# Handover of the extra tokens' expert weights, and the interleaving of the last gate batches with the u blocks on the tensor, vector and scalar engines

A Trainium2 kernel in raw Bass, reviewed for correctness before it was run.

## The reference

~~~python
import jax, jax.numpy as jnp
from jax import lax
import numpy as np
D_MODEL = 1024
BATCH = 1
SEQ = 512
DEPTH = 1
N_META = 16
BLOCK = 128
N_PAD = BLOCK - N_META
HG_HEADS = 4
HG_DK = 128
HG_DV = 128
HG_WIDTH = HG_HEADS * HG_DK
AT_QHEADS = 8
AT_KVHEADS = 2
AT_GROUP = AT_QHEADS // AT_KVHEADS
AT_HDIM = 64
AT_WIDTH = AT_QHEADS * AT_HDIM
AT_KV_WIDTH = AT_KVHEADS * AT_HDIM
WINDOW = 128
IN_COLS = 4 * HG_WIDTH + AT_WIDTH + 2 * AT_KV_WIDTH + 2 * D_MODEL
PK_HEADS = 8
N_KEYS = 128
N_EXPERTS = N_KEYS * N_KEYS
D_QUERY = 256
D_HALF = D_QUERY // 2
TOPK = 16
TOK_BLOCK = 256
EPS = 1e-6
kernel_name = "hybrid_hgrn2_swa_sink_peer_block"
def _rmsnorm(x, g):
    xf = x.astype(jnp.float32)
    y = xf * lax.rsqrt(jnp.mean(xf * xf, axis=-1, keepdims=True) + EPS)
    return (y * g.astype(jnp.float32)).astype(x.dtype)
def _hgrn2(q, f_logit, v, lb):
    B, L = q.shape[:2]
    lb = lb.reshape(HG_HEADS, HG_DK).astype(jnp.float32)
    f = lb + (1.0 - lb) * jax.nn.sigmoid(f_logit.astype(jnp.float32))
    logf = jnp.log(f)
    k = 1.0 - f
    pad = ((0, 0), (N_PAD, 0), (0, 0), (0, 0))
    qf = jnp.pad(q.astype(jnp.float32), pad)
    logf = jnp.pad(logf, pad)
    k = jnp.pad(k, pad)
    vf = jnp.pad(v.astype(jnp.float32), pad)
    nc = (L + N_PAD) // BLOCK
    def to_chunks(t):
        return t.reshape(B, nc, BLOCK, HG_HEADS, t.shape[-1]).transpose(1, 0, 3, 2, 4)
    causal = jnp.tril(jnp.ones((BLOCK, BLOCK), dtype=bool))[:, :, None]
    def step(S, inp):
        qc, lc, kc, vc = inp
        A = jnp.cumsum(lc, axis=2)
        diff = A[:, :, :, None, :] - A[:, :, None, :, :]
        decay = jnp.where(causal, jnp.exp(jnp.where(causal, diff, 0.0)), 0.0)
        scores = jnp.einsum('bhtsd,bhsd->bhts', qc[:, :, :, None, :] * decay, kc)
        o = (jnp.einsum('bhts,bhse->bhte', scores, vc)
             + jnp.einsum('bhtd,bhde->bhte', qc * jnp.exp(A), S))
        A_end = A[:, :, -1:, :]
        S = (jnp.exp(A_end[:, :, 0, :])[..., None] * S
             + jnp.einsum('bhsd,bhse->bhde', kc * jnp.exp(A_end - A), vc))
        return S, o
    S0 = jnp.zeros((B, HG_HEADS, HG_DK, HG_DV), jnp.float32)
    _, o = lax.scan(step, S0, (to_chunks(qf), to_chunks(logf), to_chunks(k), to_chunks(vf)))
    o = o.transpose(1, 0, 3, 2, 4).reshape(B, nc * BLOCK, HG_HEADS, HG_DV)
    return o[:, N_PAD:]
def _swa_sinks(q, k, v, sinks):
    B, L = q.shape[:2]
    P = L + N_PAD
    nb = P // BLOCK
    pad = ((0, 0), (N_PAD, 0), (0, 0), (0, 0))
    qb = jnp.pad(q, pad).reshape(B, nb, BLOCK, AT_KVHEADS, AT_GROUP, AT_HDIM)
    kp = jnp.pad(k, pad).reshape(B, nb, BLOCK, AT_KVHEADS, AT_HDIM)
    vp = jnp.pad(v, pad).reshape(B, nb, BLOCK, AT_KVHEADS, AT_HDIM)
    def band(t):
        prev = jnp.pad(t, ((0, 0), (1, 0), (0, 0), (0, 0), (0, 0)))[:, :-1]
        return jnp.concatenate([prev, t], axis=2)
    kb, vb = band(kp), band(vp)
    km, vm = k[:, :N_META], v[:, :N_META]
    scale = AT_HDIM ** -0.5
    s_band = jnp.einsum('bnqhgd,bnshd->bnhgqs', qb, kb).astype(jnp.float32) * scale
    s_meta = jnp.einsum('bnqhgd,bmhd->bnhgqm', qb, km).astype(jnp.float32) * scale
    qpos = jnp.arange(nb * BLOCK).reshape(nb, BLOCK) - N_PAD
    kpos = qpos[:, :1] - BLOCK + jnp.arange(2 * BLOCK)[None, :]
    band_mask = ((kpos[:, None, :] >= N_META)
                 & (kpos[:, None, :] <= qpos[:, :, None])
                 & (qpos[:, :, None] - kpos[:, None, :] < WINDOW))
    meta_mask = jnp.arange(N_META)[None, None, :] <= qpos[:, :, None]
    neg = jnp.finfo(jnp.float32).min
    s_band = jnp.where(band_mask[None, :, None, None], s_band, neg)
    s_meta = jnp.where(meta_mask[None, :, None, None], s_meta, neg)
    s_sink = jnp.broadcast_to(
        sinks.reshape(AT_KVHEADS, AT_GROUP).astype(jnp.float32)[None, None, :, :, None, None],
        s_band.shape[:-1] + (1,))
    p = jax.nn.softmax(jnp.concatenate([s_band, s_meta, s_sink], axis=-1), axis=-1)
    p_band = p[..., :2 * BLOCK].astype(v.dtype)
    p_meta = p[..., 2 * BLOCK:2 * BLOCK + N_META].astype(v.dtype)
    o = (jnp.einsum('bnhgqs,bnshd->bnqhgd', p_band, vb)
         + jnp.einsum('bnhgqm,bmhd->bnqhgd', p_meta, vm))
    return o.reshape(B, P, AT_WIDTH)[:, N_PAD:]
def _peer(h, w_q, subkeys, u, v):
    B, L, D = h.shape
    T = B * L
    Tp = -(-T // TOK_BLOCK) * TOK_BLOCK
    t = jnp.pad(h.reshape(T, D), ((0, Tp - T), (0, 0))).reshape(Tp // TOK_BLOCK, TOK_BLOCK, D)
    def block(xb):
        q = (xb @ w_q).reshape(TOK_BLOCK, PK_HEADS, 2, D_HALF)
        s = jnp.einsum('thcd,hcnd->thcn', q, subkeys).astype(jnp.float32)
        sv, si = lax.top_k(s, TOPK)
        cand = sv[:, :, 0, :, None] + sv[:, :, 1, None, :]
        cand_idx = si[:, :, 0, :, None] * N_KEYS + si[:, :, 1, None, :]
        top_s, pos = lax.top_k(cand.reshape(TOK_BLOCK, PK_HEADS, TOPK * TOPK), TOPK)
        idx = jnp.take_along_axis(cand_idx.reshape(TOK_BLOCK, PK_HEADS, TOPK * TOPK), pos, axis=-1)
        g = jax.nn.softmax(top_s, axis=-1)
        a = jax.nn.gelu(jnp.einsum('td,thkd->thk', xb, u[idx]).astype(jnp.float32), approximate=False)
        w = (g * a).astype(xb.dtype)
        return jnp.einsum('thk,thkd->td', w, v[idx])
    out = lax.map(block, t)
    return out.reshape(Tp, D)[:T].reshape(B, L, D)
def setup_inputs(seed: int = 0) -> dict:
    key = jax.random.key(seed)
    ks = jax.random.split(key, 17)
    f32 = jnp.float32
    nrm = lambda k, shape, s: jax.random.normal(k, shape, f32) * s
    return {
        "x": nrm(ks[0], (BATCH, SEQ, D_MODEL), 1.0),
        "meta_tokens": nrm(ks[1], (N_META, D_MODEL), 1.0),
        "mix_norm_g": 1.0 + nrm(ks[2], (DEPTH, D_MODEL), 0.02),
        "w_in": nrm(ks[3], (DEPTH, D_MODEL, IN_COLS), D_MODEL ** -0.5),
        "b_gate": nrm(ks[4], (DEPTH, 2 * D_MODEL), 0.02),
        "hg_lb_logits": nrm(ks[5], (DEPTH + 1, HG_WIDTH), 0.1),
        "hg_norm_g": 1.0 + nrm(ks[6], (DEPTH, HG_HEADS * HG_DV), 0.02),
        "attn_sinks": nrm(ks[7], (DEPTH, AT_QHEADS), 0.5),
        "w_branch_hg": nrm(ks[8], (DEPTH, HG_HEADS * HG_DV, D_MODEL), (HG_HEADS * HG_DV) ** -0.5),
        "w_branch_attn": nrm(ks[9], (DEPTH, AT_WIDTH, D_MODEL), AT_WIDTH ** -0.5),
        "w_out": nrm(ks[10], (DEPTH, D_MODEL, D_MODEL), D_MODEL ** -0.5),
        "ffn_norm_g": 1.0 + nrm(ks[11], (DEPTH, D_MODEL), 0.02),
        "peer_w_q": nrm(ks[12], (DEPTH, D_MODEL, PK_HEADS * D_QUERY), D_MODEL ** -0.5),
        "peer_subkeys": nrm(ks[13], (DEPTH, PK_HEADS, 2, N_KEYS, D_HALF), D_HALF ** -0.5),
        "peer_u": nrm(ks[14], (DEPTH, N_EXPERTS, D_MODEL), D_MODEL ** -0.5),
        "peer_v": nrm(ks[15], (DEPTH, N_EXPERTS, D_MODEL), 0.5),
        "final_norm_g": 1.0 + nrm(ks[16], (D_MODEL,), 0.02),
    }
def reference(x, meta_tokens, mix_norm_g, w_in, b_gate, hg_lb_logits, hg_norm_g, attn_sinks,
              w_branch_hg, w_branch_attn, w_out, ffn_norm_g, peer_w_q, peer_subkeys,
              peer_u, peer_v, final_norm_g):
    B = x.shape[0]
    h = jnp.concatenate(
        [jnp.broadcast_to(meta_tokens[None].astype(x.dtype), (B, N_META, D_MODEL)), x], axis=1)
    L = h.shape[1]
    lbs = jnp.cumsum(jax.nn.softmax(hg_lb_logits.astype(jnp.float32), axis=0), axis=0)
    sizes = (HG_WIDTH, HG_WIDTH, HG_WIDTH, HG_HEADS * HG_DV, AT_WIDTH, AT_KV_WIDTH, AT_KV_WIDTH, D_MODEL, D_MODEL)
    offsets = [int(o) for o in np.cumsum(sizes)[:-1]]
    for l in range(DEPTH):
        y = _rmsnorm(h, mix_norm_g[l])
        z = y @ w_in[l]
        hq, hf, hi, hgate, aq, ak, av, ga, gb = jnp.split(z, offsets, axis=-1)
        o_hg = _hgrn2(hq.reshape(B, L, HG_HEADS, HG_DK), hf.reshape(B, L, HG_HEADS, HG_DK),
                      hi.reshape(B, L, HG_HEADS, HG_DV), lbs[l])
        o_hg = _rmsnorm(o_hg, hg_norm_g[l].reshape(HG_HEADS, HG_DV)).astype(h.dtype)
        o_hg = o_hg.reshape(B, L, HG_HEADS * HG_DV) * jax.nn.silu(hgate)
        o_at = _swa_sinks(aq.reshape(B, L, AT_QHEADS, AT_HDIM), ak.reshape(B, L, AT_KVHEADS, AT_HDIM),
                          av.reshape(B, L, AT_KVHEADS, AT_HDIM), attn_sinks[l])
        gl = (jnp.concatenate([ga, gb], axis=-1) + b_gate[l]).astype(jnp.float32)
        g_hg = jax.nn.sigmoid(gl[..., :D_MODEL]).astype(h.dtype)
        g_at = jax.nn.sigmoid(gl[..., D_MODEL:]).astype(h.dtype)
        m = g_hg * (o_hg @ w_branch_hg[l]) + g_at * (o_at @ w_branch_attn[l])
        h = h + m @ w_out[l]
        h = h + _peer(_rmsnorm(h, ffn_norm_g[l]), peer_w_q[l], peer_subkeys[l], peer_u[l], peer_v[l])
    return _rmsnorm(h, final_norm_g)[:, N_META:]
_drawn_inputs = setup_inputs
def setup_inputs(seed=0):
    import zlib
    import numpy as np
    out = dict(_drawn_inputs(seed))
    spreads = {}
    factors = {'b_gate': 4.14, 'hg_norm_g': 2.715, 'attn_sinks': 61.629, 'final_norm_g': 8.19}
    for name, (base, spread) in spreads.items():
        noise = np.random.default_rng([zlib.crc32(name.encode()), seed]).standard_normal(out[name].shape)
        drawn = base * np.exp(spread * noise) if base else spread * noise
        out[name] = __import__('jax').numpy.asarray(drawn.astype(out[name].dtype))
    for name, factor in factors.items():
        out[name] = (out[name] * factor).astype(out[name].dtype)
    return out
~~~

## The kernel before

This version passed the check below.

Parts that the change does not touch are left out, as marked.

~~~python
from contextlib import ExitStack
import concourse.bass as bass
from concourse import mybir
F32 = mybir.dt.float32
F32R = mybir.dt.float32r
U32 = mybir.dt.uint32
ALU = mybir.AluOpType
ACT = mybir.ActivationFunctionType
AX_X = mybir.AxisListType.X
P = 128
D = 1024
DC = D // P
TOK = 512
TT = TOK // P
META = 16
LEN = META + TOK
EPS = 1e-6
HH = 4
CH = 32
HALF = CH // 2
NCH = TOK // CH
NBLK = LEN // HALF
TINY = 1e-37
AQ = 8
HD = 64
BAND = 2 * P
KEYS = BAND + META
HIDDEN = -1e30
RH = 8
RS = 2 * RH
NK = 128
TOP = 16
PAIRS = [TOP // (a + 1) for a in range(TOP)]
STARTS = [sum(PAIRS[:a]) for a in range(TOP)]
CAND = sum(PAIRS)
LOWEST = -3.0e38
Z_META = 10
Z_REST = 12
N_Z = Z_META + Z_REST
N_GATE = 16
T_GATE = N_Z
T_BRANCH = T_GATE + N_GATE
T_OUT = T_BRANCH + DC
T_KEYS = T_OUT + DC
T_WQ = T_KEYS + 2
N_TILES = T_WQ + RS
HELD = (5, 6, 7)
DENSE = TOK - P
DTILES = TT - 1
GRP = 4
NGRP = NK // GRP
GT = 32
NPIECE = DENSE // GT
BATCH = 8
PB = GT // BATCH
EXTRA = GT
XP = EXTRA // GT
UCOLS = DENSE - EXTRA
UP = UCOLS // GT
QUAD = P // GT
PIECES = [*range(XP, NPIECE), *range(XP)]
NBATCH = DENSE // BATCH
NMAIN = UCOLS // BATCH
XBATCH = NBATCH - NMAIN
FILL = (5, 5, 6)
GROUP = len(FILL)
U_TOP = 20
LAG = 56
NGROUP = NMAIN // GROUP
U_FILL = 2 * NGROUP + 1
LOOPED = 4
U_AFTER = LAG - U_TOP - U_FILL
NPAIR = NK - LAG
assert NMAIN % GROUP == 2 and U_TOP % 2 == 0 and NPAIR % 2 == 0
SUMS_POS, SUMS_I, SUMS_J, TURN_J = U_TOP - 5, U_TOP - 3, U_TOP - 2, U_TOP - 1
ITEMS = 2 * P
SLOTS = 4
ITEMS_FIRST = 2 * SLOTS
DOTS = 32
FIN_AT = NK - 6
GATES_TURN = 24
GATES_HG = 24
GATES_MID = 8
GATES_AT = 256
HEADS = TT * AQ // 2
HD_AT = 2
TURNED = 12
SPAN = LEN // 2
XSUM_AT = 1
LO_AT = 4
SCAN_AT = 9
WARM = (9, 4, 0, 0, 3, 0, 0, 0)
PER = P // CH
assert GATES_TURN + TT * GATES_HG + GATES_MID + GATES_AT == N_GATE * 3 * DC
EARLY = 2 * P
SPLIT = (("hi", "hi"), ("hi", "lo"), ("lo", "hi"))
# ... lines 97 to 99 left out
def gates_before(n):
    return GATES_TURN + TT * GATES_HG + GATES_MID + min(GATES_AT, GATES_AT * 2 * n // (2 * HEADS + 1))
def gate_blocks_done(first, last):
    return range(first // (3 * DC), last // (3 * DC))
def items_before(m):
    paired = ITEMS_FIRST + (8 * min(m, NPAIR) + 2) // 3
    return min(ITEMS, paired + (5 * max(m - NPAIR, 0) + 3) // 4)
def extra_before(batch):
    return min(EXTRA, 4 * batch // 5)
def batch_tokens(batch):
    return (EXTRA + batch * BATCH) % DENSE
class Chain:
    def __init__(self, eng, sem):
# ... lines 113 to 121 left out
def build(nc, xT, x, params, sinks, ffn_g, final_g, wstream, uT, u, v, gates_dram, acc_dram, out):
    ctx = ExitStack()
    with ctx:
        BASE = 16512
        def at(name, shape, dt, offset):
            return nc.alloc_sbuf_tensor_at(name, shape, dt, offset=BASE + offset)
        def sem(name):
            return ctx.enter_context(nc.semaphore(name))
        C, A, B, Z, G0, RING, E, X = 0, 8192, 41984, 58880, 105344, 138112, 162688, 179584
        ident = at("ident", [P, P], F32, C)
        ones = at("ones", [P, P], F32, C + 512)
        iota = at("iota", [P, P], F32, C + 1024)
# ... lines 134 to 214 left out
        pick_w = at("pick_w", [P, P], F32, C + 4480)
        col_g = at("col_g", [P, DENSE], F32, C + 4992)
        hot_i = at("hot_i", [P, 2, BATCH, NK], F32, 52224)
        hot_g = at("hot_g", [P, 2, BATCH, NK], F32, E + 4096)
# ... lines 219 to 225 left out
        act4 = at("act4", [P, 2 * DC, TOK], F32, G0)
        gidx_x = at("gidx_x", [P, EXTRA], U32, C + 7936)
        dots_x = at("dots_x", [P, EXTRA], F32, C + 8064)
        pick_x = at("pick_x", [P, P], F32, E + 13696)
        ynat_x = at("ynat_x", [P, XP, D], F32, 60416 + 16 * UCOLS * 4)
        vraw = at("vraw", [P, 2, D], F32, E + 4096)
        vw = {k: at("vw" + k, [P, 2, D], F32R, 35840 + i * 8192) for i, k in enumerate(("hi", "lo"))}
        act_w = {k: at("aw" + k, [P, 2, DENSE], F32R, 52224 + i * 3072) for i, k in enumerate(("hi", "lo"))}
        gmat = at("gmat", [P, 2, NPIECE, GRP, GT], F32, E + 16384)
        prod = at("prod", [P, 2, DENSE], F32, E + 28672)
        rows = [at(f"rows{s}", [P, D], F32, E + o) for s, o in enumerate((32768, 45056, 36864, 40960))]
        fin_o = at("fin_o", [P, TT, D], F32, G0)
# ... lines 238 to 242 left out
        ACC_STORES = range(16, 25)
        stores += [tokens_in_pieces(act3[0][:])]
        stores += [act4[:, 0:UP, i * GT:(i + 1) * GT] for i in range((P + EXTRA) // GT)]
        HOLE_STORES = range(26, len(stores))
        stores += [tokens_in_pieces(act1[:, i]) for i in range(19)] + [tokens_in_pieces(act3[1][:])]
# ... lines 248 to 252 left out
        ps = ctx.enter_context(nc.psum_tensor("ps", [P, 8, 512], F32))
        vec, poo = sem("vec"), sem("poo")
        names = """ones_ok par_in sink_in acc_in fin_in consts early_in early_hi early_lo xsq_ok xadd_ok xsum_ok sd_ok rstd_ok z_copied gate_copied yhi_ok y_ok w_hi w_lo w_used z_out
# ... lines 256 to 259 left out
            ei_mm gate_mm ej_mm col_ok hot_ok g_mm g_out
            ynx_in gx_ok wx_gelu wx_ok wx_mm acc_out acc_back u_hi u_lo v_hi v_lo u_mm gelu_ok prod_ok aw_hi aw_ok v_mm o2_mm o2_out item_ok dots_gelu dots_ok
            fss_ok fsd_ok fin_ok stored"""
        S = {n: sem(n) for n in names.split()}
        w_in, g_store, u_in, v_in, gm_in = ([sem(f"{n}{k}") for k in range(2)] for n in ("w_in", "g_store", "u_in", "v_in", "gm_in"))
        row_in = [sem(f"row_in{s}") for s in range(SLOTS)]
        xt_in = [sem(f"xt_in{c}") for c in range(DC)]
        block = ctx.enter_context(nc.Block())
# ... lines 268 to 275 left out
        def _(sp):
# ... lines 277 to 292 left out
            for k in range(2):
                sp.wait_ge(S["w_lo"], N_TILES - 1 + k)
                load_u(k)
            with sp.Fori(1, U_TOP // 2 + 1, 1) as it:
                for k in range(2):
                    sp.wait_ge(S["u_lo"], it * 2 + (k - 1))
# ... lines 299 to 305 left out
            def next_gates(g):
                need(sp, S["prod_ok"], (g - 1) * GRP)
                sp.dma_start(gmat[:, g % 2].rearrange("p c i t -> p (c i t)"), gates_dram[g]).then_inc(gm_in[g % 2], 16)
            for n in range(U_TOP + 2, LAG - 1):
                next_u(n)
            sp.wait_ge(S["g_mm"], DENSE // 4)
            next_v(0)
            next_u(LAG - 1)
# ... lines 314 to 324 left out
            for m in range(NK):
# ... lines 326 to 335 left out
                if m == LAG + HOLE_STORES[-1] + 3:
                    sp.wait_ge(S["u_mm"], NK)
                    sp.wait_ge(S["prod_ok"], LAG + HOLE_STORES[-1] + 1)
                    sp.dma_start(fin_g[:], final_g.to_broadcast([P, D])).then_inc(S["fin_in"], 16)
# ... lines 340 to 348 left out
        def _(pool):
# ... lines 350 to 352 left out
            pool.iota(iota[:], [[1, P]], base=0, channel_multiplier=0, allow_small_or_imprecise_dtypes=True)
            pool.memset(ident[:], 0.0)
            pool.memset(bandmask[:], 0.0)
            pool.memset(within[:], 0.0)
            chain.done(pool.memset(chunkmask[:], 1.0))
            chain.done(pool.affine_select(out=ident[:], in_=ident[:], compare_op=ALU.not_equal, fill=1.0,
                                          base=0, pattern=[[-1, P]], channel_multiplier=1))
            chain.done(pool.affine_select(out=bandmask[:, 0:P], in_=bandmask[:, 0:P], compare_op=ALU.is_gt,
# ... lines 361 to 405 left out
            def u_split(n):
                pool.wait_ge(S["u_hi"], n + 1)
                pool.tensor_tensor(uw["lo"][:, n % 2, :], uraw[:, n % 2, :], uw["hi"][:, n % 2, :].bitcast(F32),
                                   ALU.subtract).then_inc(S["u_lo"], 1)
            for n in range(U_TOP + 1):
                if n == 4:
                    pool.wait_ge(S["topf_ok"], 1)
# ... lines 413 to 416 left out
            def gather_x(q):
                need(pool, S["item_ok"], q - SLOTS + 1)
                pool.indirect_dma_start(out=rows[q % SLOTS][:], out_offset=None, in_=u,
                                        in_offset=bass.IndirectOffsetOnAxis(ap=gidx_x[:, q:q + 1], axis=0)
                                        ).then_inc(row_in[q % SLOTS], 16)
            def gather(q):
                n = EXTRA + q
                need(pool, S["item_ok"], n - SLOTS + 1)
                pool.indirect_dma_start(out=rows[n % SLOTS][:], out_offset=None, in_=u if q < P else v,
                                        in_offset=bass.IndirectOffsetOnAxis(ap=gidx[:, q % P:q % P + 1], axis=0)
                                        ).then_inc(row_in[n % SLOTS], 16)
            pool.wait_ge(S["gx_ok"], 1)
            for q in range(SLOTS):
                gather_x(q)
            ahead = SLOTS
            for f in range(LAG - U_TOP - 1):
                u_split(U_TOP + 1 + f)
                while ahead < EXTRA and ahead - SLOTS < extra_before(min(NMAIN, f // 2 * GROUP + f % 2 + 1)):
                    gather_x(ahead)
                    ahead += 1
                if f == U_FILL - 1:
                    pool.wait_ge(S["gidx_ok"], 1)
                    for q in range(SLOTS):
                        gather(q)
            assert ahead == EXTRA
            for q in range(SLOTS, ITEMS):
                gather(q)
        def transposed_dst(n):
# ... lines 445 to 455 left out
        def _(act):
# ... lines 457 to 617 left out
            def u_split(n, k):
                act.wait_ge(u_in[k], (n - k) * 8 + 16)
                need(act, S["u_mm"], n - 1)
                act.activation(uw["hi"][:, k, :], uraw[:, k, :], ACT.Copy).then_inc(S["u_hi"], 1)
            for n in range(RS + 1):
# ... lines 623 to 638 left out
            def gelu(n):
                act.wait_ge(S["u_mm"], n + 1)
                if n == ACC_STORES[0]:
                    act.wait_ge(S["acc_out"], 16)
                if n == LAG - 1:
                    act.wait_ge(S["g_mm"], DENSE // 4)
                if n >= LAG:
                    act.wait_ge(S["prod_ok"], n - LAG + 1)
                act.activation(stored_act(n), tokens_in_pieces(ps[:, n % 2, 0:UCOLS]), ACT.Gelu).then_inc(S["gelu_ok"], 1)
            def squares(tt):
                act.activation(fin_sq[:], acc[:, tt, :], ACT.Square, accum_out=rowstat[:, 0, tt:tt + 1]).then_inc(S["fss_ok"], 1)
            def spread(tt):
                act.wait_ge(S["fss_ok"], tt + 1)
                act.activation(rowstat[:, 1, tt:tt + 1], rowstat[:, 0, tt:tt + 1], ACT.Sqrt, bias=eps[:],
                               scale=1.0 / D).then_inc(S["fsd_ok"], 1)
            def v_split(m):
                act.wait_ge(v_in[m % 2], m // 2 * 16 + 16)
                need(act, S["v_mm"], m - 1)
                act.activation(vw["hi"][:, m % 2, :], vraw[:, m % 2, :], ACT.Copy).then_inc(S["v_hi"], 1)
            def weight_hi(m):
                act.wait_ge(S["prod_ok"], m + 1)
                need(act, S["v_mm"], m - 1)
                act.activation(act_w["hi"][:, m % 2, :], prod[:, m % 2, :], ACT.Copy).then_inc(S["aw_hi"], 1)
            for n in range(U_TOP):
                if n == 2:
                    act.wait_ge(S["tops_ok"], RS)
                    act.activation(top_f[:], top_i[:], ACT.Copy).then_inc(S["topf_ok"], 1)
                if n == 13:
                    act.wait_ge(S["soft"], 1)
                    act.activation(gate[:], gate[:], ACT.Exp).then_inc(S["soft_exp"], 1)
                if n == SUMS_I:
                    act.wait_ge(S["isum_mm"], 1)
                    act.activation(ei[:], grid(ps[:, 6, :]), ACT.Copy).then_inc(S["ei_ok"], 1)
                if n == SUMS_J:
                    act.wait_ge(S["jsum_mm"], 1)
                    act.activation(ej[:], grid(ps[:, 7, :]), ACT.Copy).then_inc(S["ej_ok"], 1)
                if n == TURN_J:
                    act.wait_ge(S["gate_mm"], 1)
                    act.activation(col_g[:], ps[:, 4, 0:DENSE], ACT.Copy).then_inc(S["col_ok"], 1)
                if n < U_TOP - 1:
                    u_split(n + 2, n % 2)
                    gelu(n)
            def gates_out(batch):
                o, s = batch // PB, batch % PB
                c = PIECES[o]
                for q in range(2):
                    act.wait_ge(S["g_mm"], 2 * batch + q + 1)
                    if s == q == 0:
                        need(act, g_store[o % 2], o // 2 * 16)
                    t = s * BATCH + q * 4
                    act.activation(piece[o % 2][:, :, t:t + 4].rearrange("p i t -> p t i"),
                                   ps[:, 4 + batch % 2 * 2 + q, :].rearrange("p (t i) -> p t i", t=4), ACT.Copy
                                   ).then_inc(S["g_out"], 1)
                if s == PB - 1:
                    act.wait_ge(S["g_out"], (o + 1) * 2 * PB)
                    act.dma_start(gates_dram[:, :, c * GRP * GT:(c + 1) * GRP * GT].rearrange("g j r -> j g r"),
                                  piece[o % 2][:].rearrange("p (g i) t -> p g (i t)", i=GRP)).then_inc(g_store[o % 2], 16)
            for batch in range(NMAIN):
                group, s = divmod(batch, GROUP)
                if s != 1:
                    n = U_TOP + 2 * group + s // 2
                    u_split(n + 1, (n + 1) % 2)
                    gelu(n - 1)
                if batch == NMAIN - 2:
                    act.wait_ge(S["item_ok"], EXTRA)
                    for g in range(QUAD):
                        ins = act.activation(pick_x[0:GT, g * GT:(g + 1) * GT], dots_x[g * GT:(g + 1) * GT, 0:GT], ACT.Gelu)
                    ins.then_inc(S["wx_gelu"], 1)
                gates_out(batch)
            for n in range(U_TOP + U_FILL - 1, LAG):
                if n == LAG - 2:
                    act.wait_ge(g_store[0], 16 * NPIECE // 2)
                    v_split(0)
                u_split(n + 2, n % 2)
                gelu(n)
                f = n - (U_TOP + U_FILL - 1)
                for batch in range(min(NMAIN + 2 * f, NBATCH), min(NMAIN + 2 * f + 2, NBATCH)):
                    gates_out(batch)
            for k in range(2):
                act.wait_ge(g_store[k], 16 * NPIECE // 2)
            weight_hi(0)
            v_split(1)
            weight_hi(1)
            summed = [next(vb for vb in range(NK) if items_before(vb + 1) >= DOTS * (c + 1)) for c in range(P // DOTS)]
            for vb in range(NK):
                n = LAG + vb
                if n < NK:
                    if n + 2 < NK:
                        u_split(n + 2, n % 2)
                    gelu(n)
                if vb + 2 < NK:
                    v_split(vb + 2)
                    weight_hi(vb + 2)
                if vb - 1 in summed:
                    c = summed.index(vb - 1)
                    act.wait_ge(S["item_ok"], EXTRA + DOTS * (c + 1))
                    act.activation(dots[:, c * DOTS:(c + 1) * DOTS], dots[:, c * DOTS:(c + 1) * DOTS], ACT.Gelu
                                     ).then_inc(S["dots_gelu"], 1)
                if vb == FIN_AT:
                    act.wait_ge(S["item_ok"], EXTRA + ITEMS)
                    act.wait_ge(S["u_mm"], NK)
                    squares(0)
                    spread(0)
            for tt in range(1, TT):
                act.wait_ge(S["o2_out"], 2 * tt)
                squares(tt)
                spread(tt)
        @block.vector
        def _(dve):
            chain = Chain(dve, vec)
            dve.wait_ge(S["early_hi"], 1)
            dve.tensor_tensor(w["lo"][:, 0, 0:EARLY], raw[:, 0, 0:EARLY], w["hi"][:, 0, 0:EARLY].bitcast(F32),
                              ALU.subtract).then_inc(S["early_lo"], 1)
            dve.wait_ge(S["par_in"], 16)
            for c in range(DC):
                if c == 1:
                    dve.wait_ge(S["w_hi"], 1)
                    dve.tensor_tensor(w["lo"][:, 0, EARLY:D], raw[:, 0, EARLY:D], w["hi"][:, 0, EARLY:D].bitcast(F32),
                                      ALU.subtract).then_inc(S["w_lo"], 1)
                if c == LO_AT:
                    dve.wait_ge(S["w_hi"], 2)
# ... lines 760 to 997 left out
            flat_pos = pos_u[:].rearrange("p n k -> p (n k)")
            dve.tensor_copy(identr[:], ident[:])
            chain.done(dve.tensor_copy(ps[:, 4, :], flat_pos))
            dve.tensor_scalar(clip[:], ps[:, 4, :], float(STARTS[RH]), None, ALU.min)
            for a in range(1, RH + 1):
                ins = dve.tensor_scalar(below[:, a - 1, :], ps[:, 4, :], float(STARTS[a]), -float(PAIRS[a - 1]),
# ... lines 1004 to 1053 left out
            def item_x(q):
                row = rows[q % SLOTS]
                dve.wait_ge(row_in[q % SLOTS], q // SLOTS * 16 + 16)
                dve.scalar_tensor_tensor(out=row[:], in0=row[:], scalar=1.0, in1=ynat_x[:, 0, :], op0=ALU.mult,
                                         op1=ALU.mult, accum_out=dots_x[:, q:q + 1]).then_inc(S["item_ok"], 1)
            def item(q):
                n, k = EXTRA + q, q % P
                row = rows[n % SLOTS]
                dve.wait_ge(row_in[n % SLOTS], n // SLOTS * 16 + 16)
                if q < P:
                    dve.scalar_tensor_tensor(out=row[:], in0=row[:], scalar=1.0, in1=ynat[:, 0, :], op0=ALU.mult,
                                             op1=ALU.mult, accum_out=dots[:, k:k + 1]).then_inc(S["item_ok"], 1)
                else:
                    if k % DOTS == 0:
                        dve.wait_ge(S["dots_ok"], k // DOTS + 1)
                    if k:
                        dve.wait_ge(S["item_ok"], n)
                    dve.scalar_tensor_tensor(out=acc[:, 0, :], in0=row[:], scalar=pick_w[:, k:k + 1], in1=acc[:, 0, :],
                                             op0=ALU.mult, op1=ALU.add).then_inc(S["item_ok"], 1)
            def scaled(tt):
                if tt == 0:
                    dve.wait_ge(S["fin_in"], 16)
                dve.wait_ge(S["fsd_ok"], tt + 1)
                chain.done(dve.reciprocal(rowstat[:, 2, tt:tt + 1], rowstat[:, 1, tt:tt + 1]))
                for own in [slice(0, D)] if tt < TT - 1 else [slice(0, 512), slice(512, D)]:
                    dve.scalar_tensor_tensor(out=fin_o[:, tt, own], in0=acc[:, tt, own], scalar=rowstat[:, 2, tt:tt + 1],
                                             in1=fin_g[:, own], op0=ALU.mult, op1=ALU.mult).then_inc(S["fin_ok"], 1)
            every = iota[:].unsqueeze(1).to_broadcast([P, BATCH, NK])
            spread = lambda bank, first: ps[:, bank, first:first + BATCH].unsqueeze(2).to_broadcast([P, BATCH, NK])
            dve.wait_ge(S["gidx_ok"], 1)
            dve.wait_ge(S["ei_mm"], 1)
            dve.wait_ge(S["ej_mm"], 1)
            dve.wait_ge(S["col_ok"], 1)
            def hots(batch):
                s, first = batch % 2, batch_tokens(batch)
                if batch < NMAIN and (batch == 0 or first % P == 0):
                    need(dve, S["hot_ok"], batch)
                    tile = first // P * P
                    chain.done(dve.tensor_copy(ps[:, 2, DENSE:TOK], col_g[:, tile:tile + P]))
                if batch == NMAIN:
                    dve.wait_ge(S["wx_mm"], 1)
                need(dve, S["g_mm"], 2 * (batch - 1))
                hot_j = chain.mark(dve.tensor_tensor(hot_g[:, s], every, spread(3, first), ALU.is_equal))
                dve.tensor_tensor(hot_i[:, s], every, spread(2, first), ALU.is_equal)
                chain.until(hot_j)
                weights = spread(2, DENSE + first % P) if batch < NMAIN else spread(3, DENSE + first)
                dve.tensor_tensor(hot_g[:, s], hot_g[:, s], weights, ALU.mult).then_inc(S["hot_ok"], 1)
            dve.wait_ge(S["ynx_in"], 16 * QUAD)
            for batch in range(NMAIN):
                hots(batch)
                for q in range(extra_before(batch), extra_before(batch + 1)):
                    item_x(q)
                if batch == NMAIN - 2:
                    dve.wait_ge(S["wx_gelu"], 1)
                    own = pick_x[0:GT, :]
                    dve.tensor_tensor(own, own, gate[0:GT, 1].rearrange("p h k -> p (h k)"), ALU.mult
                                      ).then_inc(S["wx_ok"], 1)
            item(0)
            item(1)
            for batch in range(NMAIN, NBATCH):
                hots(batch)
                if batch == NMAIN + 1:
                    item(2)
                    item(3)
            dve.wait_ge(S["u_lo"], LAG)
            v_split(0)
            item(4)
            item(5)
            weigh(0)
            weigh(1)
            weight_lo(0)
            u_split(LAG)
            v_split(1)
            weight_lo(1)
            weigh(2)
            item(6)
            item(7)
            u_split(LAG + 1)
            summed = [next(vb for vb in range(NK) if items_before(vb + 1) >= DOTS * (c + 1)) for c in range(P // DOTS)]
            for vb in range(NK):
                first, last = items_before(vb), items_before(vb + 1)
                middle = (first + last) // 2 if vb < NPAIR else first
                if LAG + vb + 2 < NK:
                    u_split(LAG + vb + 2)
                for q in range(first, middle):
                    item(q)
                if vb + 2 < NK:
                    v_split(vb + 2)
                    weight_lo(vb + 2)
                if vb + 3 < NK:
                    weigh(vb + 3)
                for q in range(middle, last):
                    item(q)
                if vb - 2 in summed:
                    c = summed.index(vb - 2)
                    own = slice(c * DOTS, (c + 1) * DOTS)
                    dve.wait_ge(S["dots_gelu"], c + 1)
                    dve.tensor_tensor(pick_w[:, own], dots[:, own], flat_tile(gate)[:, own], ALU.mult
                                      ).then_inc(S["dots_ok"], 1)
                if vb == FIN_AT:
                    scaled(0)
            dve.wait_ge(S["acc_back"], 16)
            for tt in range(1, TT):
                for j in (2 * tt - 2, 2 * tt - 1):
                    own = acc[:, tt, j % 2 * 512:(j % 2 + 1) * 512]
                    dve.wait_ge(S["o2_mm"], j + 1)
                    dve.tensor_tensor(own, own, ps[:, 2 + j, :], ALU.add).then_inc(S["o2_out"], 1)
                if tt > 1:
                    scaled(tt - 1)
            scaled(TT - 1)
        @block.tensor
        def _(pe):
            def three(dst, lhs, rhs, first, last):
                for i, (a, b) in enumerate(SPLIT):
                    ins = pe.matmul(dst, lhs[a], rhs[b], start=first and i == 0, stop=last and i == 2)
                return ins
            def parts(t, *index):
                return {k: t[k].__getitem__((slice(None),) + index) for k in t}
            def project(k, rhs, dst):
                for c in range(DC):
                    own = parts(rhs, c, slice(META, LEN)) if rhs is y else parts(rhs, c)
# ... lines 1175 to 1241 left out
            for n in range(TURNED):
# ... lines 1243 to 1255 left out
                for q, src in enumerate(srcs):
                    ins = pe.transpose(ps[0:rows, 6 + n % 2, q * P:(q + 1) * P], src, ident[:])
                ins.then_inc(S["tr_mm"], 1)
                gate_products(n * GATES_TURN // TURNED, (n + 1) * GATES_TURN // TURNED)
# ... lines 1260 to 1294 left out
            def turn_outputs(tt):
                pe.wait_ge(S["on_ok"], tt + 1)
                for r in range(PER):
                    own = slice(r * P, (r + 1) * P)
                    ins = pe.transpose(ps[:, tt % 2, own], o_nat[:, own], ident[:])
                ins.then_inc(S["ot_mm"], 1)
            for h in range(HH):
# ... lines 1302 to 1338 left out
            def turn(p):
                pe.wait_ge(S["anorm"], p + 1)
                need(pe, S["atr_out"], 2 * p)
                for s in range(2):
                    for q in range(0 if p >= 4 else 1, 2):
                        pe.transpose(ps[:, 4 + s, q * P:(q + 1) * P], atp[:, s, q * P:(q + 1) * P], ident[:])
                    ins = pe.transpose(ps[0:META, 4 + s, BAND:BAND + P], atp[:, s, BAND:KEYS], ident[:])
                ins.then_inc(S["atr_mm"], 1)
            def values(p):
# ... lines 1348 to 1399 left out
            def turn_ynat(tt):
                pe.wait_ge(S["ynat_ok"], tt + 1)
                for c in range(DC):
                    ins = pe.transpose(ps[:, 2 * tt + c // 4, c % 4 * P:(c % 4 + 1) * P],
                                       ynat[:, tt, c * P:(c + 1) * P], ident[:])
                    if c % 4 == 3:
                        ins.then_inc(S["ht_mm"], 1)
# ... lines 1407 to 1432 left out
            def u_step(n, k, c):
                return three(ps[:, k, 0:UCOLS], parts(uw, k, slice(c * P, (c + 1) * P)), parts(hT, c, slice(P + EXTRA, TOK)),
                             c == 0, c == DC - 1)
            def u_ready(n):
                pe.wait_ge(S["u_lo"], n + 1)
                need(pe, S["gelu_ok"], n - 1)
            def u_block(n, k):
                u_ready(n)
                for c in range(DC):
                    ins = u_step(n, k, c)
                ins.then_inc(S["u_mm"], 1)
            for n in range(RS + 1):
                if n < 2:
# ... lines 1446 to 1455 left out
                    need(pe, S["s_out"], r - 1)
                    for tt in range(TT):
                        ins = three(ps[:, 2 + r % 2, tt * P:(tt + 1) * P], parts(q2, r % 2, slice(tt * P, (tt + 1) * P)),
                                    parts(keys, r), True, True)
                    ins.then_inc(S["s_mm"], 1)
            def added(bank, tiles):
                for i, t in enumerate(tiles):
                    ins = pe.matmul(ps[:, bank, :], identr[:], t, start=i == 0, stop=i == len(tiles) - 1)
                return ins
            def turned_picks(bank, t):
                for tt in range(1, TT):
                    ins = pe.transpose(ps[:, bank, (tt - 1) * P:tt * P], t[:, tt].rearrange("p h k -> p (h k)"), ident[:])
                return ins
            for n in range(1, U_TOP):
                if n == SUMS_POS:
                    pe.wait_ge(S["pos_ok"], 1)
                    added(5, [clip[:]] + [below[:, a - 1, :] for a in range(1, RH + 1)]).then_inc(S["posb_mm"], 1)
                if n == SUMS_I:
                    pe.wait_ge(S["isteps_ok"], 1)
                    added(6, [step_of(0, a) for a in range(TOP)]).then_inc(S["isum_mm"], 1)
                if n == SUMS_J:
                    pe.wait_ge(S["jsteps_ok"], 1)
                    added(7, [step_of(1, b) for b in range(TOP)]).then_inc(S["jsum_mm"], 1)
                    pe.wait_ge(S["ei_ok"], 1)
                    turned_picks(2, ei).then_inc(S["ei_mm"], 1)
                    pe.wait_ge(S["gate_ok"], 1)
                    turned_picks(4, gate).then_inc(S["gate_mm"], 1)
                if n == TURN_J:
                    pe.wait_ge(S["ej_ok"], 1)
                    turned_picks(3, ej).then_inc(S["ej_mm"], 1)
                u_block(n, n % 2)
            def gate_batch(batch, own):
                pe.wait_ge(S["hot_ok"], batch + 1)
                for q in range(2):
                    bank = 4 + own % 2 * 2 + q
                    need(pe, S["g_out"], 2 * batch + (q - 3))
                    for t in range(4):
                        ins = pe.matmul(ps[:, bank, t * P:(t + 1) * P], hot_g[:, own % 2, q * 4 + t, :],
                                        hot_i[:, own % 2, q * 4 + t, :], start=True, stop=True)
                    ins.then_inc(S["g_mm"], 1)
            def gate_groups(it, first, last):
                for own in range(first * GROUP, last * GROUP):
                    group, s = divmod(own, GROUP)
                    gate_batch(it * (LOOPED * GROUP) + own, own)
                    for chunk_ in range(sum(FILL[:s]), sum(FILL[:s + 1])):
                        k, c = divmod(chunk_, DC)
                        if c == 0:
                            u_ready(it * (2 * LOOPED) + (U_TOP + 2 * group + k))
                        ins = u_step(None, k, c)
                        if c == DC - 1:
                            ins.then_inc(S["u_mm"], 1)
            pe.wait_ge(S["col_ok"], 1)
            pe.wait_ge(S["gidx_ok"], 1)
            gate_groups(0, 0, LOOPED)
            with pe.Fori(1, NGROUP // LOOPED, 1) as it:
                gate_groups(it, 0, LOOPED)
            gate_groups(0, NGROUP // LOOPED * LOOPED, NGROUP)
            n = U_TOP + U_FILL - 1
            for batch in range(NMAIN - 2, NMAIN):
                gate_batch(batch, batch)
                if batch == NMAIN - 2:
                    u_ready(n)
                for c in range(batch % 2 * 4, batch % 2 * 4 + 4):
                    ins = u_step(None, n % 2, c)
            ins.then_inc(S["u_mm"], 1)
            pe.wait_ge(S["wx_ok"], 1)
            pe.transpose(ps[:, 3, DENSE:DENSE + EXTRA], pick_x[0:EXTRA, :], ident[0:EXTRA, 0:EXTRA]).then_inc(S["wx_mm"], 1)
            for f in range(U_AFTER):
                for batch in range(min(NMAIN + 2 * f, NBATCH), min(NMAIN + 2 * f + 2, NBATCH)):
                    gate_batch(batch, batch)
                n = U_TOP + U_FILL + f
                u_block(n, n % 2)
            pe.wait_ge(S["g_out"], DENSE // 4)
            def v_ready(m):
                pe.wait_ge(S["v_lo"], m + 1)
                pe.wait_ge(S["aw_ok"], m + 1)
            def v_bank(k, j, first, last):
                return three(ps[:, 2 + j, :], parts(act_w, k, slice(j // 2 * P, (j // 2 + 1) * P)),
                             parts(vw, k, slice(j % 2 * 512, (j % 2 + 1) * 512)), first, last)
            def v_block(m, k, first=False):
                v_ready(m)
                for j in range(2 * DTILES):
                    ins = v_bank(k, j, first, False)
                ins.then_inc(S["v_mm"], 1)
            for k in range(2):
                u_block(LAG + k, k)
                v_block(k, k, first=k == 0)
            with pe.Fori(1, NPAIR // 2, 1) as it:
                for k in range(2):
                    u_block(it * 2 + (LAG + k), k)
                    v_block(it * 2 + k, k)
            with pe.Fori(NPAIR // 2, NK // 2 - 1, 1) as it:
                for k in range(2):
                    v_block(it * 2 + k, k)
            v_ready(NK - 2)
            for k, tt in ((0, 1), (0, 2), (1, 1), (1, 2), (0, 3), (1, 3)):
                if (k, tt) == (1, 1):
                    v_ready(NK - 1)
                for j in (2 * tt - 2, 2 * tt - 1):
                    ins = v_bank(k, j, False, k == 1)
                    if k == 1:
                        ins.then_inc(S["o2_mm"], 1)
def kernel(x, meta_tokens, mix_norm_g, w_in, b_gate, hg_lb_logits, hg_norm_g, attn_sinks, w_branch_hg,
           w_branch_attn, w_out, ffn_norm_g, peer_w_q, peer_subkeys, peer_u, peer_v, final_norm_g):
    import numpy as np
    from concourse import bacc
    from concourse.bass_utils import run_bass_kernel_spmd
    a = np.asarray
    def columns(t):
        return a(t).reshape(-1, P).T
    def blocks(t):
        t = a(t)
        return t.reshape(DC, P, t.shape[1] // P, P).transpose(2, 1, 0, 3).reshape(-1, P, D)
    tokens = a(x)[0]
    both = np.concatenate([a(meta_tokens), tokens], axis=0)
    w = a(w_in)[0]
    width = HH * P
    f, q, v_, og = w[:, width:2 * width], w[:, 0:width], w[:, 2 * width:3 * width], w[:, 3 * width:4 * width]
    at0 = 4 * width
    aq, ak, av = w[:, at0:at0 + AQ * HD], w[:, at0 + 512:at0 + 640], w[:, at0 + 640:at0 + 768]
    aq = aq.reshape(D, 2, 4, HD).transpose(0, 2, 1, 3).reshape(D, AQ * HD)
    wb_at = a(w_branch_attn)[0].reshape(2, 4, HD, D).transpose(1, 0, 2, 3).reshape(AQ * HD, D)
    gates = w[:, at0 + 768:]
    branch = np.concatenate([a(w_branch_hg)[0], wb_at], axis=0)
    keys = a(peer_subkeys)[0].reshape(RS, NK, P).transpose(2, 0, 1).reshape(P, 2, RH * NK).transpose(1, 0, 2)
    wstream = np.concatenate([blocks(f), blocks(q), blocks(v_), blocks(ak), blocks(av), blocks(og), blocks(aq),
                              blocks(gates), blocks(branch), a(w_out)[0].reshape(DC, P, D), keys,
                              blocks(a(peer_w_q)[0])], axis=0)
# ... lines 1584 to 1600 left out
    ins = [nc.dram_tensor(k, t.shape, F32, kind="ExternalInput").ap() for k, t in arrays.items()]
    gates_dram = nc.dram_tensor("gates_dram", [NGRP, P, NPIECE * GRP * GT], F32, kind="Internal").ap()
    acc_dram = nc.dram_tensor("acc_dram", [P, TT - 1, D], F32, kind="Internal").ap()
    out = nc.dram_tensor("out", (TOK, D), F32, kind="ExternalOutput").ap()
# ... lines 1605 to 1608 left out
~~~

## The change

The change takes the `wx` handover for the 32 extra tokens off the critical path at the end of the gate batches. The scalar engine applies Gelu to the extra dots one batch earlier. The tensor engine transposes the weights before batch 43's gate matmuls instead of after them, and batches 42 to 47 now each alternate with half a u block. Items 0 to 3 no longer have to cover the handover's latency, so the vector engine runs them after all the hot tiles are made.

~~~diff
--- before.py
+++ after.py
@@ -698,9 +698,9 @@
                 if s != 1:
                     n = U_TOP + 2 * group + s // 2
                     u_split(n + 1, (n + 1) % 2)
                     gelu(n - 1)
-                if batch == NMAIN - 2:
+                if batch == NMAIN - 3:
                     act.wait_ge(S["item_ok"], EXTRA)
                     for g in range(QUAD):
                         ins = act.activation(pick_x[0:GT, g * GT:(g + 1) * GT], dots_x[g * GT:(g + 1) * GT, 0:GT], ACT.Gelu)
                     ins.then_inc(S["wx_gelu"], 1)
@@ -1107,15 +1107,12 @@
                     dve.wait_ge(S["wx_gelu"], 1)
                     own = pick_x[0:GT, :]
                     dve.tensor_tensor(own, own, gate[0:GT, 1].rearrange("p h k -> p (h k)"), ALU.mult
                                       ).then_inc(S["wx_ok"], 1)
-            item(0)
-            item(1)
             for batch in range(NMAIN, NBATCH):
                 hots(batch)
-                if batch == NMAIN + 1:
-                    item(2)
-                    item(3)
+            for q in range(SLOTS):
+                item(q)
             dve.wait_ge(S["u_lo"], LAG)
             v_split(0)
             item(4)
             item(5)
@@ -1509,22 +1506,22 @@
             gate_groups(0, 0, LOOPED)
             with pe.Fori(1, NGROUP // LOOPED, 1) as it:
                 gate_groups(it, 0, LOOPED)
             gate_groups(0, NGROUP // LOOPED * LOOPED, NGROUP)
-            n = U_TOP + U_FILL - 1
-            for batch in range(NMAIN - 2, NMAIN):
+            for batch in range(NMAIN - 2, NBATCH):
+                n = U_TOP + U_FILL - 1 + (batch - (NMAIN - 2)) // 2
+                if batch == NMAIN - 1:
+                    pe.wait_ge(S["wx_ok"], 1)
+                    pe.transpose(ps[:, 3, DENSE:DENSE + EXTRA], pick_x[0:EXTRA, :], ident[0:EXTRA, 0:EXTRA]
+                                 ).then_inc(S["wx_mm"], 1)
                 gate_batch(batch, batch)
-                if batch == NMAIN - 2:
+                if batch % 2 == 0:
                     u_ready(n)
                 for c in range(batch % 2 * 4, batch % 2 * 4 + 4):
                     ins = u_step(None, n % 2, c)
-            ins.then_inc(S["u_mm"], 1)
-            pe.wait_ge(S["wx_ok"], 1)
-            pe.transpose(ps[:, 3, DENSE:DENSE + EXTRA], pick_x[0:EXTRA, :], ident[0:EXTRA, 0:EXTRA]).then_inc(S["wx_mm"], 1)
-            for f in range(U_AFTER):
-                for batch in range(min(NMAIN + 2 * f, NBATCH), min(NMAIN + 2 * f + 2, NBATCH)):
-                    gate_batch(batch, batch)
-                n = U_TOP + U_FILL + f
+                if batch % 2:
+                    ins.then_inc(S["u_mm"], 1)
+            for n in range(U_TOP + U_FILL + XBATCH // 2, LAG):
                 u_block(n, n % 2)
             pe.wait_ge(S["g_out"], DENSE // 4)
             def v_ready(m):
                 pe.wait_ge(S["v_lo"], m + 1)
~~~

## The check

The check is the build for the chip, then a run in the instruction-level simulator with its race detector on. The run must end, and the outputs must be finite and agree with the reference within bounds. The ways it can end:

A. it passes
B. a data race: two accesses to the same memory (SBUF, PSUM or DRAM) that nothing orders, a PSUM bank conflict among them
C. a semaphore race: a wait that different increments can meet, or an increment or clear that is not ordered with a wait and can change what the wait sees
D. deadlock or hang: instructions wait on each other for ever, whether the build finds the cycle, the simulator stops, or the run times out
E. NaN or inf turns up in an output or on the way
F. wrong values: finite, but they differ from the reference by more than the check allows
G. a read of memory that was never written or still holds another tile's data, or an access out of bounds
H. the build refuses the kernel: no space, an operand or instruction that the hardware rules do not allow, or a check of the builder such as low-precision accumulation
I. the chip stops the program with an error

## The review, before the run

Numbers used: DENSE 384, EXTRA 32, UCOLS 352, NMAIN 44, NBATCH 48, U_TOP 20, U_FILL 29, LAG 56.

**Earlier Gelu on the scalar engine (batch 41).**
- `extra_before(40)` is 32, so DVE finishes the last `item_x` in batch 39. That batch needs only `g_mm` 76.
- Pool issues the last `gather_x` at f=23, after u_split(44). ACT supplies that split's `u_hi` in batch 35.
- ACT's wait `item_ok >= EXTRA` at batch 41 can therefore always be met.
- `pick_x` is written by ACT, then DVE after `wx_gelu`, then read by PE after `wx_ok`. This is ordered.

**New PE loop, batches 42 to 47.**
- n is 48, 48, 49, 49, 50, 50. Chunks 0–3 run on even batches and 4–7 on odd ones. `u_mm` rises once per block, and the tail loop covers 51 to 55. All blocks up to 55 are present once.
- `u_ready(49)` needs `u_lo` 50 and `gelu_ok` 48. ACT's batch 42 does u_split(49) and gelu(47).
- `u_ready(50)` needs u_split(50) and gelu(48). ACT does both after block 48.
- gate_batch(46) and (47) need `g_out` up to 90 and 92, from gates_out(44) and (45). ACT runs these before it waits for block 49. There is no cycle.
- Gate banks 4–7 keep the `2 * batch + (q - 3)` guard. u banks 0 and 1 keep `gelu_ok`.

**Items 0 to 3 moved.**
- Their gathers are issued at f=28, needing `item_ok` at most 32. gather(4) needs 33, and Pool's last u_split comes before it. `u_lo >= LAG` is still reached.
- Item order and counts are unchanged.
- `vraw` over `hot_g` is still guarded by `g_mm` 96. `act_w` over `hot_i` is still guarded by the full `g_store` counts.

**PSUM bank 3 (least trust).**
- PE now runs `pe.wait_ge(S["wx_ok"], 1)` and the transpose into `ps[:, 3, DENSE:DENSE + EXTRA]` before gate_batch(43).
- DVE increments `wx_ok` in batch 42 and goes straight on to hots(43). There `hot_j` reads `spread(3, first)` with first = (32+344) % 384 = 376, which is bank 3, columns 376–383, all 128 partitions.
- hots(43) waits only for `g_mm` 84, which is PE's batch 41. The `wx_mm` wait applies only at `batch == NMAIN`, that is 44.
- On the PE side, the transpose has seen `hot_ok` 43 through gate_batch(42). The wait for `hot_ok` 44, which would prove that hots(43) has finished reading, is inside gate_batch(43), now after the transpose.
- Nothing orders PE's write of bank 3 against DVE's read of bank 3 in either direction.
- Before the change, gate_batch(43) came first, so `hot_ok` 44 covered every earlier read of the bank, and `wx_mm` covered the later ones.
- The bytes are disjoint (376–383 against 384–415), so the values would be right. However, the Trainium skill's page "PSUM — Partial Sum Buffer" states that a PE write and a VectorE access to the same bank and partition quadrant collide even at disjoint columns, and it asks for guarding by bank. The transpose covers all four quadrants.
- Typical timing probably keeps the two apart: PE has eight gate matmuls and twelve u matmuls first. That is luck, not a semaphore. A detector that compares orderings would report it, while one that needs byte overlap or actual simultaneity would not.

**Other points.**
- The transpose shape is unchanged: 32 by 128 in, 128 by 32 out. It clears bank 3's written bits but not its data, and nothing accumulates there, as before.
- Numerics are untouched, since the same operations run in another order. No allocation changed.

Chances: A 0.25, B 0.67, C 0.02, D 0.03, E 0.005, F 0.01, G 0.005, H 0.005, I 0.005.

Forecast: B

## The result

The version failed with a data race.

~~~text
PsumBankConflict: PSUM bank conflict (core 0): PE WRITE(ps) and the earlier DVE READ(ps) both use PSUM bank 3, partitions 0-31, and nothing orders them: the earlier instruction is DVE instruction #1035 and engine PE is only synchronized with DVE instructions through #1034. Two engines may not access one 2048-byte PSUM bank within the same 32-partition quadrant at the same time, reads included and whether or not their bytes overlap (here partitions 0-127 on DVE and 0-127 on PE): the bank is one single-ported RAM per partition and the hardware does not arbitrate. On trn2 the NEFF runs to completion and NRT reports TRAINIUM_NC_ERROR_TYPE_PSUM_COLLISION (NRT_EXEC_COMPLETED_WITH_ERR, code 1004), a colliding read can return corrupted data and a colliding Activation or DVE write is mostly dropped; measured for every pairing of a PE write, an Activation read or write and a DVE read or write in one block, clean across quadrants and across banks. Order the two with a semaphore wait, or put them on different banks. (neuron-cc's scheduler fences such pairs, in a pass concourse does not run; Tile serializes the accesses to each PSUM bank.)
Prior Instruction I-6329 : DVE TensorTensor wait:S[g_mm]>=84 out=[dt.float32@hot_g_143_set+1024:[[2048, 128], [1, 1024]]] in=[dt.float32@iota_51_set:[[128, 128], [0, 8], [1, 128]], dt.float32@ps_set+1912:[[4096, 128], [1, 8], [0, 128]]] op=AluOpType.is_equal  update:S[vec]++1
Current Instruction I-12515 :  PE Matmult wait:S[wx_ok]>=1 out=[dt.float32@ps_set+1920:[[4096, 128], [1, 32]]] in=[dt.float32@ident_49_set:[[128, 32], [1, 32]], dt.float32@pick_x_159_set:[[128, 32], [1, 128]]] start_tensor_calc=True stop_tensor_calc=True is_transpose=True tile_size=(32, 128) tile_position=(0, 0)  update:S[wx_mm]++1
~~~

## The repair

A later version passed the same check. Against the failing version:

~~~diff
--- before.py
+++ after.py
@@ -1505,18 +1505,19 @@
             pe.wait_ge(S["gidx_ok"], 1)
             gate_groups(0, 0, LOOPED)
             with pe.Fori(1, NGROUP // LOOPED, 1) as it:
                 gate_groups(it, 0, LOOPED)
             gate_groups(0, NGROUP // LOOPED * LOOPED, NGROUP)
             for batch in range(NMAIN - 2, NBATCH):
                 n = U_TOP + U_FILL - 1 + (batch - (NMAIN - 2)) // 2
                 if batch == NMAIN - 1:
                     pe.wait_ge(S["wx_ok"], 1)
+                    pe.wait_ge(S["hot_ok"], NMAIN)
                     pe.transpose(ps[:, 3, DENSE:DENSE + EXTRA], pick_x[0:EXTRA, :], ident[0:EXTRA, 0:EXTRA]
                                  ).then_inc(S["wx_mm"], 1)
                 gate_batch(batch, batch)
                 if batch % 2 == 0:
                     u_ready(n)
                 for c in range(batch % 2 * 4, batch % 2 * 4 + 4):
                     ins = u_step(None, n % 2, c)
                 if batch % 2:
                     ins.then_inc(S["u_mm"], 1)
~~~

## Why

**The fault.** The change moves the `pick_x` transpose on PE from after the loop over batches 42 and 43 to just before batch 43's gate matmuls. In the failing version PE runs `pe.wait_ge(S["wx_ok"], 1)`, then the transpose into `ps[:, 3, DENSE:DENSE + EXTRA]`, then `gate_batch(43)`.

On DVE, `wx_ok` is raised in the trip `batch == NMAIN - 2`, which is 42, by the multiply into `pick_x`. DVE then enters `hots(43)`. The index there is `batch_tokens(43)` = (32 + 43 × 8) % 384 = 376, so `hot_j` reads `spread(3, first)`: bank 3, columns 376 to 383, on all partitions.

The tool's numbers fit this trip. The DVE input is `ps_set+1912`, and 1912 − 3 × 512 = 376. Its wait is `S[g_mm]>=84`, and 2 × (43 − 1) = 84. Its output starts at `hot_g` element 1024, which is slot 1. The PE output is `ps_set+1920`, which is column 384 of the same bank.

**What orders the two.**
- PE's latest evidence about DVE before the transpose is `wx_ok`, raised just before `hot_j` of batch 43. The tool says the same: PE is synchronised through #1034, and the read is #1035.
- `hots(43)` waits for `g_mm` 84, which PE raises in batch 41. That says nothing of the transpose.
- The guard `dve.wait_ge(S["wx_mm"], 1)` applies only when `batch == NMAIN`, which is 44, so it starts one batch too late to cover this read.

The read and the write may therefore come in either order or together. The bytes are disjoint (376–383 and 384–415), so the conflict is over the bank.

In the older version `gate_batch(43)` came first. Its `pe.wait_ge(S["hot_ok"], batch + 1)` asks for 44, and the transpose inherited that ordering without naming it. Moving the transpose ahead of that wait lost it.

**The repair.** One line does it: `pe.wait_ge(S["hot_ok"], NMAIN)` before the transpose. `hot_ok` rises once per `hots` call, on its last multiply. That multiply comes after `chain.until(hot_j)`, so `hot_ok` 44 means the bank 3 read of batch 43 has finished. The next DVE read of bank 3, in batch 44, waits for `wx_mm`. The read and the write are now ordered on both sides.

This is a cure and not a silencing: a completion semaphore puts the read before the write. It adds no cycle, because `hots(43)` needs nothing from PE beyond batch 41. It should cost little, since `gate_batch(43)` waits for the same value directly afterwards; no timing is shown.

**What has nothing to do with it.** The repair leaves the earlier Gelu on the scalar engine, the later place of items 0 to 3 and the new interleaving of u halves as they were, and the version passes. Waiting for `wx_mm` in `hots(43)` instead would order the write before the read, but DVE would then have to wait for PE's transpose before it makes batch 43's hot tiles (not run).

**Not settled.** The runs do not show whether the two accesses met in simulated time; the message reports missing order. No output values of the failing version are shown.

## On a chip

It could do harm if the two accesses met: the Trainium skill's page "PSUM — Partial Sum Buffer" measures that a TensorE write and a VectorE read of one bank and quadrant raise `PSUM_COLLISION` (status 1004) even at disjoint columns, and the colliding read mostly returns wrong data. Here that could corrupt batch 43's `hot_g` comparison and so its gates. Whether the timing on a chip would bring them together is not shown.

## The review in hindsight

The review named the fault and chose the right letter. The deciding step was to compare the index of each wait with the index of the batch: "The wait for `hot_ok` 44, which would prove that hots(43) has finished reading, is inside gate_batch(43), now after the transpose." It also worked out column 376 and saw that the `wx_mm` guard begins only at batch 44. The column matches the tool's message, and the guard's start can be read in the code.

Two points were weaker. It left 0.25 on a pass, apparently because a detector "that needs byte overlap or actual simultaneity would not" report it, although the check's own list under letter B counts a PSUM bank conflict as a data race and the page it cited guards by bank. And "Typical timing probably keeps the two apart" was a guess: it counted PE's twenty matmuls but gave no time for DVE's work, so the comparison was incomplete. Neither point changed the forecast.

## What to carry to other kernels

When an instruction is moved earlier on one engine, list every wait it passes on the way, and ask what each of them proved for it besides its own purpose. Here a wait meant for the gate matmuls was also the only order between a PSUM write and another engine's read. Check PSUM by bank and quadrant and not by columns alone, and check that a guard on the other engine begins at the first trip that can now overlap.
